# A change to a kernel

A Trainium2 kernel in raw Bass. Each change is traced through the code before it is run; then its result is given, and at the end why.

## The inputs

From the reference program:

~~~python
D_MODEL = 2048
BATCH = 1
SEQ = 256
DEPTH = 1
DEC_BATCH = 8
DEC_SEQ = 4
PAST_LEN = 1024
PAGE_SIZE = 128
HEAD_DIM_A = 128
N_HEADS_A = D_MODEL // 256
C_A = N_HEADS_A * HEAD_DIM_A
IDX_HEADS = 8
IDX_DIM = 64
TOPK_MAX = 256
Q_BLOCK = 32
HEAD_B = 64
N_HEADS_B = D_MODEL // 128
C_B = N_HEADS_B * HEAD_B
D_DECAY = 64
D_AAA = 64
D_GATE = 160
LNX_EPS = 64e-5
D_FF = -(-8 * D_MODEL // (3 * 256)) * 256
ROPE_THETA = 500000.0
ROPE_FRACTION = 4
NORM_EPS = 1e-6
COLS_A = [C_A, C_A, C_A, IDX_HEADS * IDX_DIM, IDX_DIM, IDX_HEADS, D_MODEL, D_MODEL]
COLS_B = [C_B, C_B, C_B, D_DECAY, D_AAA, D_GATE]
N_IN_A = 3 * C_A + IDX_HEADS * IDX_DIM + IDX_DIM + IDX_HEADS + 2 * D_MODEL
N_IN_B = 3 * C_B + D_DECAY + D_AAA + D_GATE
kernel_name = 'hybrid_dsa_rwkv7_decoder_step'
~~~

The reference program's inputs, by name, type and shape:

~~~text
x_prompt: float32 [1, 256, 2048]
x_sample: float32 [8, 4, 2048]
cache_k: float32 [1, 80, 128, 8, 128]
cache_v: float32 [1, 80, 128, 8, 128]
cache_kidx: float32 [1, 80, 128, 64]
state_wkv: float32 [1, 8, 16, 64, 64]
state_shift: float32 [1, 8, 2048]
page_table: int32 [8, 8]
g_mix: float32 [1, 2048]
w_in: float32 [1, 2048, 11112]
mu_b: float32 [1, 3360]
w0: float32 [1, 1024]
w2: float32 [1, 64, 1024]
a0: float32 [1, 1024]
a2: float32 [1, 64, 1024]
g2: float32 [1, 160, 1024]
k_k: float32 [1, 1024]
k_a: float32 [1, 1024]
r_k: float32 [1, 16, 64]
lnx_w: float32 [1, 1024]
lnx_b: float32 [1, 1024]
w_pa: float32 [1, 1024, 2048]
w_pb: float32 [1, 1024, 2048]
w_o: float32 [1, 2048, 2048]
g_ffn: float32 [1, 2048]
w_gate: float32 [1, 2048, 5632]
w_up: float32 [1, 2048, 5632]
w_down: float32 [1, 5632, 2048]
g_final: float32 [2048]
~~~

## The kernel

This version passes the check below. Parts that the changes do not touch are left out, as marked.

~~~python
from contextlib import ExitStack
import numpy as np
import concourse.bass as bass
from concourse import mybir
F32 = mybir.dt.float32
F32R = mybir.dt.float32r
I32 = mybir.dt.int32
ALU = mybir.AluOpType
ACT = mybir.ActivationFunctionType
AX = mybir.AxisListType
P = 128
DM, SEQ, NB, NS, PAST, PAGE = 2048, 256, 8, 4, 1024, 128
NSAMP = NB * NS
NT = SEQ + NSAMP
NX = NT + NB
KT = DM // P
HA, DH = 8, 128
IH, IDIM = 8, 64
HB, DB = 16, 64
CT = HB * DB // P
DFF = 5632
FT = DFF // P
FQ = FT // 4
NPG = PAST // PAGE
CH = 32
NCH = SEQ // CH
TOPK_P, TOPK_S = 64, 256
POOL = (NB * NPG) + (NB * NPG) // 4
EPS, LNX_EPS = 1e-6, 64e-5
SCALE = DH ** -0.5
WI_SCALE = IH ** -0.5 * IDIM ** -0.5
NEG, TAKEN = -1e30, -3e38
E_HALF = float(np.exp(-0.5))
U_SMALL, U_RKV, U_IDX, U_QKV, U_GA, U_MIX, U_O, U_FF = 0, 3, 27, 33, 57, 73, 105, 121
U_DOWN = U_FF + 2 * FT
U_END = U_DOWN + 4 * KT
CONST = {}
# ... lines 38 to 44 left out
NCONST = _at
PRM = {}
# ... lines 47 to 51 left out
NPRM = _at
def constants():
    c = np.zeros((P, NCONST), np.float32)
    def put(name, a):
        at, w = CONST[name]
        c[: a.shape[0], at:at + a.shape[1]] = a
# ... lines 58 to 60 left out
    pos = np.concatenate([np.arange(SEQ), np.tile(PAST + np.arange(NS), NB)]).astype(np.float32)
    for name, d, reps in (("A", DH, 1), ("I", IDIM, 2)):
# ... lines 63 to 74 left out
        put("cos" + name, np.tile(cos, (reps, 1)))
        put("sin" + name, np.tile(sin, (reps, 1)))
    s, t = np.arange(CH)[:, None], np.arange(CH)[None, :]
    put("gmask", np.tile(np.concatenate([s < t, s <= t], 1).astype(np.float32), (4, 1)))
# ... lines 79 to 87 left out
    put("pick", np.tile(np.eye(NSAMP), (4, 1)))
    put("keep", np.tile((np.arange(SEQ) % CH != 0).astype(np.float32), (P, 1)))
    return c
def program(nc, wst, wdn, xT, cst_d, prm_d, lora_d, kT_d, v_d, ki_d, wkv_d, pt_d, o_y, o_k, o_v, o_ki, o_wkv,
            o_shift, o_wkvs):
    with ExitStack() as ctx:
        offset = {}
        def sb(name, shape, dt=F32):
            offset[name] = (nc.sbuf_base + 31) // 32 * 32
            return ctx.enter_context(nc.sbuf_tensor(name, shape, dt))
        sems = {}
        def sem(name):
            if name not in sems:
                sems[name] = ctx.enter_context(nc.semaphore(name))
            return sems[name]
# ... lines 103 to 105 left out
        ar = sb("arena", [P, 35520])
        ptab = sb("ptab", [1, NB * NPG], I32)
        small = sb("small", [P, 1420])
        def c_(name):
            at, w = CONST[name]
            return cst[:, at:at + w]
        def p_(name, j, n=1):
            at, w = PRM[name]
            return prm[:, at + j:at + j + n]
        def area(at, *shape):
            n = int(np.prod(shape))
            v = ar[:, at:at + n]
            if len(shape) == 2:
                v = v.rearrange("p (a b) -> p a b", b=shape[1])
            if len(shape) == 3:
                v = v.rearrange("p (a b c) -> p a b c", b=shape[1], c=shape[2])
            return v
        R, K, VP = area(0, CT, NT), area(2304, CT, NT), area(4608, CT, CH + NT)
        V = VP[:, :, CH:]
        AA, DEC, KK, BV = area(7168, CT, NT), area(9472, CT, NT), area(11776, CT, NT), area(14080, CT, NT)
        ARt, BKt = area(16384, NCH, CT, 64), area(20480, NCH, CT, 64)
        Q, KA, VA = area(24576, HA, NT), area(26880, HA, NT), area(29184, HA, NT)
        QK = area(24576, 2 * HA, NT)
        QI, KI, WI = area(31488, 4, NT), area(32640, NT), area(32928, NT)
        IDXT = area(31488, 5, NT)
        YT = area(33216, CT, NT)
        RSTD = area(33216, NT)
        XT = area(16384, KT, NT)
        SQ = area(0, KT, NT)
        PV = area(20480 + 1024, 2, NT)
        LORA = area(20480 + 1024 + 2 * NT, 1024)
        SW = area(20480 + 2048 + 2 * NT, NT)
        DIF = area(20480 + 2048 + 3 * NT, NT)
        RK = area(0, 2 * CT, NT)
        LAST = area(16384 + 4608, KT, 1 + NB)
        ROPI, ROPT = area(0, 2, NT), area(22528, 2, NT)
        D0, D1 = area(16384, CT, SEQ), area(16384 + SEQ * CT, CT, SEQ)
        PD, PI = area(24576, CT, SEQ), area(26880, CT, SEQ)
        RW = area(29184, 2, HB * DB)
        SCP = area(0, 2, SEQ)
        SCS = area(512, PAST + NS)
        RL = area(1540, PAST + NS)
        RL2 = area(1540, 2, SEQ)
        SC4 = area(2568, PAST + NS)
        KIB = area(16384, 2, PAST)
        sm_at = [0]
        def sml(*shape):
            n = int(np.prod(shape))
            v = small[:, sm_at[0]:sm_at[0] + n]
            sm_at[0] += n
            if len(shape) == 2:
                v = v.rearrange("p (a b) -> p a b", b=shape[1])
            if len(shape) == 3:
                v = v.rearrange("p (a b c) -> p a b c", b=shape[1], c=shape[2])
            return v
        SG = sml(2, NT)
        MP = sml(2, SEQ)
        ps = [ctx.enter_context(nc.psum_tensor(f"ps{i}", [P, 512], F32)) for i in range(8)]
        rows_d = nc.dram_tensor("sample_rows", (6, NSAMP, HB * DB), F32)
        arbk_d = nc.dram_tensor("chunk_ar_bk", (2, NCH, P, CT * 64), F32)
        gram_d = nc.dram_tensor("gram", (NCH, P, CT * 64), F32)
        inv_d = nc.dram_tensor("inverse", (NCH, 2, CH, CT, CH), F32)
        sc_d = nc.dram_tensor("sample_scores", (NSAMP, PAST + NS), F32)
        yrow_d = nc.dram_tensor("sample_y", (NSAMP, HB * DB), F32)
        WR, WS = sml(2, IH), sml(NSAMP)
        QS, WSB = sml(2, NSAMP), sml(2, NS)
        M8 = sml(3, 8)
        PC = sml(CT, NCH)
        ROWMAX, ROWSUM = sml(2, 1), sml(2, 1)
        GS = area(24576, 2, CT * 64)
        GL, TI, TMP = area(18432, CH, CH), area(19456, CH, CH), area(20480, CH, CH)
        SAR, SBK = area(16384, CT, 64), area(16896, CT, 2, 64)
        SGR, STI = area(17920, CT, 64), area(18432, CT, CH)
        SV = area(18688, CT, 2, 64)
        UV, XS, BR = area(19712, CT, 64), area(20224, CT, 64), area(20736, CT, 64)
        ST = area(22528, CT, 64)
        RP, RD = 48, 16
        S2, TA = area(9472, RP, DB), area(12544, RP, DB)
        S3, TB = area(2304, RD, DB), area(3328, RD, DB)
        SR = area(31488, 6, NS, 64)
        SY, SA, SB = area(15616, NS, 64), area(15872, RP), area(15936, RD)
        YR = area(22528 + 512, HB * DB)
        GA = area(0, KT, NT)
        OA = area(4608, HA, NT)
        VR = area(2304, 2, HA * DH)
        VS = area(29184, HA * DH)
        G2 = area(9472, 2, 1024)
        YM, YD, Y2 = area(11520, CT, NT), area(13824, CT, NT), area(11520, CT, NT)
        PS_, PP = area(16384, 2, SEQ), area(16896, 2, SEQ)
        PT = area(17408, 2, 2, P)
        KP, VG = area(7168, NPG, HA * P), area(7168 + 8192, NPG, HA * P)
        QZ = area(23552, HA * 36)
        QZH = area(23552, HA, NSAMP)
        SEL, PICK = area(23840, NSAMP), area(23872, NSAMP)
        MXC, NMR, NMX = area(23904, 1), area(23905, NSAMP), area(23937, 1)
        SUMC, RCP = area(23938, 1), area(23939, 1)
        MSK0 = area(21248, 4, 2 * P + NSAMP)
        MSK = area(30208, 4, 2 * P + NSAMP)
        ER, PTS = area(31488, 2 * P + NSAMP), area(31776, 3, P)
        OR = area(32160, HA * DH)
        SGB, T1, T2 = area(29696, 2, NT), area(30272, 2, NT), area(30848, 2, NT)
        SQ2 = area(0, KT, NT)
        X1 = XF = hT[:, :, 0:NT]
        def over(name, base, at, shape, dt=F32R):
            return nc.alloc_sbuf_tensor_at(name, shape, dt, offset=offset[base] + 4 * at)
        W_HI = over("weights_hi", "arena", 30208, [P, 2, KT * P])
        W_LO = over("weights_lo", "ring", 0, [P, 4, KT * P])
        H_HI, H_LO = over("h_hi", "arena", 25600, [P, KT, NT]), over("h_lo", "hT", 0, [P, KT, NX])
        A_HI, A_LO = over("act_hi", "arena", 0, [P, FT, NT]), over("act_lo", "arena", FT * NT, [P, FT, NT])
        SIL, UG = over("silu_out", "arena", 34304, [P, 2, NT], F32), over("product", "arena", 34880, [P, 2, NT], F32)
        MW_HI, MH_HI = (over("mix_weights_hi", "arena", 11776, [P, 2, KT * P]),
                        over("mix_h_hi", "arena", 7168, [P, KT, NT]))
        OA_HI, OA_LO = over("oa_hi", "arena", 15872, [P, HA, NT]), over("oa_lo", "arena", 4608, [P, HA, NT])
        OB_HI, OB_LO = over("ob_hi", "arena", 18176, [P, CT, NT]), over("ob_lo", "arena", 33216, [P, CT, NT])
        MX_HI, MX_LO = over("mixed_hi", "arena", 20480, [P, KT, NT]), over("mixed_lo", "arena", 25088, [P, KT, NT])
        W_HI1 = over("first_weights_hi", "arena", 24576, [P, 2, KT * P])
        H_HI1, H_LO1 = (over("first_h_hi", "arena", 7168, [P, KT, NX]),
                        over("first_h_lo", "arena", 7168 + KT * NX, [P, KT, NX]))
        x1_d = nc.dram_tensor("residual", (P, KT, NT), F32)
        block = ctx.enter_context(nc.Block())
        class Chain:
            def __init__(self, eng, name):
                self.eng, self.sem, self.n, self.off = eng, sem(name), 0, 0
            def __call__(self, ins):
                ins.then_inc(self.sem, 1)
                self.n += 1
                self.eng.wait_ge(self.sem, self.off + self.n)
            def enter(self, turn, per):
                self.n0, self.per, self.off = self.n, per, turn * per
            def leave(self, turns):
                assert self.n - self.n0 == self.per, (self.n - self.n0, self.per)
                self.n, self.off = self.n0 + self.per * turns, 0
        def settle(eng):
            eng.sem_inc(sem("settled"), 1)
        def bc(a, shape):
            return a.unsqueeze(len(a.shape)).broadcast_to(shape)
        def recurrence(tt, ch, t, state, tmp, sums, r0, n, total):
            shape = [P, n, DB]
            def row(a):
                return SR[:, a, bass.ds(t, 1), :].broadcast_to(shape)
            ch(tt(tmp, state, row(4), ALU.mult))
            total(tmp, sums.unsqueeze(2))
            ch(tt(state, state, row(1), ALU.mult))
            ch(tt(tmp, sums.unsqueeze(2).broadcast_to(shape), row(5), ALU.mult))
            ch(tt(state, state, tmp, ALU.subtract))
            ch(tt(tmp, SR[:, 3, bass.ds(t, 1), r0:r0 + n].rearrange("p a n -> p n a").broadcast_to(shape), row(2),
                  ALU.mult))
            ch(tt(state, state, tmp, ALU.add))
            ch(tt(tmp, state, row(0), ALU.mult))
            total(tmp, SY[:, bass.ds(t, 1), r0:r0 + n].rearrange("p a n -> p n a"))
        @block.sync
        def _(sp):
            sp.dma_start(XT, xT[:, :, 0:NT]).then_inc(sem("x_in"), 16)
            sp.dma_start(cst[:, :], cst_d).then_inc(sem("const_in"), 16)
            sp.dma_start(prm[:, :], prm_d).then_inc(sem("const_in"), 16)
            sp.dma_start(hT[:, :, NT:NX], xT[:, :, NT:NX]).then_inc(sem("const_in"), 16)
            sp.dma_start(ptab[:, :], pt_d).then_inc(sem("const_in"), 16)
            sp.dma_start(LORA, lora_d[0]).then_inc(sem("lora_in"), 16)
            def unit(slot, u):
                sp.dma_start(ring[:, slot].rearrange("p k c -> p (k c)"),
                             wst[bass.ds(u, 1)].rearrange("a p n -> p (a n)")).then_inc(sem(f"w_in{slot}"), 16)
            def down_unit(slot, u):
                sp.dma_start(ring[:, slot].rearrange("p k c -> p (k c)")[:, 0:FQ * P],
                             wdn[bass.ds(u, 1)].rearrange("a p n -> p (a n)")).then_inc(sem(f"w_in{slot}"), 16)
            def units(a, b, load, shift=0):
                turns = (b - a) // 4
                if turns:
                    with sp.Fori(0, turns) as i:
                        for s in range(4):
                            sp.wait_ge(sem("unit_read"), i * 4 + (a + s - 3))
                            load((a + s) % 4, i * 4 + (a + s - shift))
                for u in range(a + 4 * turns, b):
                    sp.wait_ge(sem("unit_read"), u - 3)
                    load(u % 4, u - shift)
            for u in range(4):
                unit(u, u)
            units(4, U_GA + 12, unit)
            def k_page(b, p):
                page = sp.value_load(ptab[0:1, bass.ds(b * NPG + p, 1)], min_val=0, max_val=POOL - 1)
                sp.dma_start(KP[:, p], kT_d[bass.ds(page, 1)].rearrange("a p n -> p (a n)")).then_inc(
                    sem(f"k_in{p // 4}"), 16)
            def v_page(b, p):
                page = sp.value_load(ptab[0:1, bass.ds(b * NPG + p, 1)], min_val=0, max_val=POOL - 1)
                sp.dma_start(VG[:, p], v_d[bass.ds(page, 1)].rearrange("a p n -> p (a n)")).then_inc(
                    sem(f"v_in{p // 4}"), 16)
            sp.wait_ge(sem("ob_done"), CT // 2)
            for p in range(NPG):
                k_page(0, p)
            sp.wait_ge(sem("oa_prompt"), 2 * HA)
            sp.wait_ge(sem("wkv_out"), 16)
            for p in range(NPG):
                v_page(0, p)
            with sp.Fori(0, NB - 1) as b:
                sp.wait_ge(sem("ss_done"), b + 1)
                settle(sp)
                for p in range(NPG):
                    k_page(b + 1, p)
                sp.wait_ge(sem("pv_done"), b + 1)
                settle(sp)
                for p in range(NPG):
                    v_page(b + 1, p)
            units(U_GA + 20, U_DOWN, unit)
            units(U_DOWN, U_END, down_unit, U_DOWN)
            sp.wait_ge(sem("y_done"), 1)
            sp.dma_start(o_y, SQ2).then_inc(sem("y_out"), 16)
            sp.wait_ge(sem("y_out"), 16)
            for name, n in (("shift_out", 1), ("v_out", 1), ("k_out", 1), ("ki_out", 1), ("wkv_out", 1),
                            ("wkvs_out", 2)):
                sp.wait_ge(sem(name), 16 * n)
        @block.tensor
        def _(pe):
            mm, tr = nc.tensor.matmul, nc.tensor.transpose
            ident, ones, blk = c_("ident"), c_("ones"), c_("blk")
            def arrived(u0, s, i):
                pe.wait_ge(sem(f"w_in{(u0 + s) % 4}"), i * 16 + 16 * ((u0 + s) // 4 + 1))
            def tile(u0, s, i, rhs, n, k0=0, k1=KT):
                u = i * 4 + (u0 + s)
                if k0 == 0:
                    arrived(u0, s, i)
                    pe.wait_ge(sem("bank_free"), u + 1)
                slot, out = (u0 + s) % 4, ps[(u0 + s) % 2][:, 0:n]
                for k in range(k0, k1):
                    ins = mm(out, ring[:, slot, k, :], rhs(k), start=(k == 0), stop=(k == KT - 1))
                if k1 == KT:
                    ins.then_inc(sem("unit_read"), 1)
            def tiles(u0, u1, rhs, n):
                pe.wait_ge(sem("bank_free"), u0 + 2)
                turns = (u1 - u0) // 4
                if turns > 1:
                    with pe.Fori(0, turns) as i:
                        for s in range(4):
                            tile(u0, s, i, rhs, n)
                else:
                    turns = 0
                for u in range(u0 + 4 * turns, u1):
                    tile(u, 0, 0, rhs, n)
            def first_unit(u0, s, i):
                u = i * 4 + (u0 + s)
                pe.wait_ge(sem("first_split"), u + 1)
                pe.wait_ge(sem("bank_free"), u + 1)
                slot, out = (u0 + s) % 4, ps[(u0 + s) % 2][:, 0:NX]
                for k in range(KT):
                    if k % 4 == 0 and u0 + s == 0:
                        pe.wait_ge(sem("first_h_split"), k // 4 + 1)
                    w = slice(k * P, (k + 1) * P)
                    mm(out, W_HI1[:, (u0 + s) % 2, w], H_HI1[:, k, :], start=(k == 0), stop=False)
                    mm(out, W_HI1[:, (u0 + s) % 2, w], H_LO1[:, k, :], start=False, stop=False)
                    ins = mm(out, W_LO[:, slot, w], H_HI1[:, k, :], start=False, stop=(k == KT - 1))
                ins.then_inc(sem("unit_read"), 1)
            h_tok = (lambda k: hT[:, k, 0:NT])
            def total_squares(n, src):
                for k in range(KT):
                    if k % 4 == 0:
                        pe.wait_ge(sem("squares"), 4 * n + k // 4 + 1)
                    ins = mm(ps[7][:, 0:NT], ones, src[:, k, :], start=(k == 0), stop=(k == KT - 1))
                ins.then_inc(sem("squares_summed"), 1)
            pe.sem_inc(sem("bank_free"), 2)
            pe.sem_inc(sem("chunk_done"), 1)
            pe.wait_ge(sem("const_in"), 64)
            total_squares(0, SQ)
            for u in range(3):
                first_unit(u, 0, 0)
            with pe.Fori(0, (U_IDX - U_RKV) // 4) as i:
                for s in range(4):
                    first_unit(U_RKV, s, i)
            pe.wait_ge(sem("lora_in"), 16)
            pe.wait_ge(sem("act_stage"), 1)
# ... lines 373 to 379 left out
            for j in range(CT):
# ... lines 381 to 383 left out
                mm(ps[2 + j % 4][:, 0:NT], blk, BV[:, j, :], start=True, stop=True).then_inc(sem("norm"), 1)
            tiles(U_IDX, U_QKV, h_tok, NT)
            pe.wait_ge(sem("dve_stage"), 2)
            pe.wait_ge(sem("norm_out"), CT)
# ... lines 388 to 393 left out
            for a, src in enumerate((R, DEC, K, V, KK, BV)):
                if a >= 2:
                    pe.wait_ge(sem("rows_out"), 2 * (a - 1))
# ... lines 397 to 399 left out
                ins.then_inc(sem("rows"), 1)
            pe.wait_ge(sem("bank_free"), U_QKV + 2)
            for j in range(5):
                if j >= 2:
# ... lines 404 to 412 left out
            pe.wait_ge(sem("rows_out"), 12)
            for c in range(NCH):
                if c >= 2:
                    pe.wait_ge(sem("gram_out"), c - 1)
                for h in range(HB):
                    at, j = 64 * (h % 2), h // 2
                    ins = mm(ps[2 + c % 2][at:at + 64, j * 64:(j + 1) * 64],
                             BKt[at:at + 64, c, j, :], ARt[at:at + 64, c, j, :], start=True, stop=True)
                ins.then_inc(sem("gram"), 1)
            pe.wait_ge(sem("gram_out"), NCH)
            pe.wait_ge(sem("wi_out"), 1)
# ... lines 424 to 431 left out
            with pe.Fori(0, NB // 2) as i:
                for s in range(2):
                    pe.wait_ge(sem(f"ki_in{s}"), i * (16 * NPG) + 16 * NPG)
                    pe.wait_ge(sem("qs_done"), i * 2 + (s + 1))
                    pe.wait_ge(sem("sidx_relu"), i * 6 + 3 * (s + 1))
                    for half in range(2):
                        mm(ps[2 + half][0:NSAMP, :], QS[:, s, :], KIB[:, s, half * 512:(half + 1) * 512],
                           start=True, stop=True)
                    mm(ps[4][0:NSAMP, 0:NS], QS[:, s, :], KI[:, bass.ds(i * 2 * NS + (SEQ + s * NS), NS)],
                       start=True, stop=True).then_inc(sem("sidx"), 1)
                    pe.wait_ge(sem("sidx_relu"), i * 6 + 3 * (s + 2))
                    pe.wait_ge(sem("sc_out"), i * 2 + (s + 1))
                    settle(pe)
                    for half in range(2):
                        mm(ps[5 + half][0:NS, :], WSB[0:NSAMP, s, :], RL[0:NSAMP, half * 512:(half + 1) * 512],
                           start=True, stop=True)
                    mm(ps[7][0:NS, 0:NS], WSB[0:NSAMP, s, :], RL[0:NSAMP, PAST:PAST + NS],
                       start=True, stop=True).then_inc(sem("sidx_sum"), 1)
            tiles(U_QKV, U_GA, h_tok, NT)
            pe.wait_ge(sem("bank_free"), U_GA + 2)
            pe.wait_ge(sem("sc_out"), NB + 1)
            with pe.Fori(0, HA) as i:
# ... lines 454 to 458 left out
            def chunk(i, s):
                n = i * 4 + s
                tile(U_GA, s, i, h_tok, NT, 0, 4)
                pe.wait_ge(sem("sbk_in"), i * 128 + 32 * (s + 1))
                pe.wait_ge(sem("sv_done"), 2 * n + 2)
                settle(pe)
                for j in range(CT):
                    tr(ps[4 + j // 4][:, (j % 4) * P:(j % 4 + 1) * P], SBK[:, j].rearrange("p a n -> p (a n)"), ident)
# ... lines 467 to 469 left out
                ins.then_inc(sem("turned"), 1)
                tile(U_GA, s, i, h_tok, NT, 4, 8)
                pe.wait_ge(sem("sgr_in"), i * 64 + 16 * (s + 1))
                pe.wait_ge(sem("sar_in"), i * 64 + 16 * (s + 1))
                pe.wait_ge(sem("turned_out"), 4 * n + 4)
                pe.wait_ge(sem("state"), n + 1)
                settle(pe)
                def x_out(h):
                    at, j = 64 * (h % 2), h // 2
                    return at, j, ps[2][at:at + CH, j * 64:(j + 1) * 64]
# ... lines 480 to 487 left out
                ins.then_inc(sem("x_done"), 1)
                tile(U_GA, s, i, h_tok, NT, 8, 11)
                pe.wait_ge(sem("sti_in"), i * 128 + 32 * (s + 1))
                pe.wait_ge(sem("x_out"), 2 * n + 2)
                pe.wait_ge(sem("br_out"), 4 * n + 4)
                settle(pe)
                for h in range(HB):
                    at, j = 64 * (h % 2), h // 2
                    ins = mm(ps[4][at:at + CH, j * 64:(j + 1) * 64], STI[at:at + CH, j, :], XS[at:at + CH, j, :],
                             start=True, stop=True)
                ins.then_inc(sem("u_done"), 1)
                tile(U_GA, s, i, h_tok, NT, 11, 13)
                pe.wait_ge(sem("u_out"), 2 * n + 2)
                pe.wait_ge(sem("y_out_of_bank"), n + 1)
                settle(pe)
                for h in range(HB):
                    at, j = 64 * (h % 2), h // 2
# ... lines 505 to 514 left out
                ins.then_inc(sem("chunk_done"), 1)
                tile(U_GA, s, i, h_tok, NT, 13, KT)
            with pe.Fori(0, 2) as i:
                for s in range(4):
# ... lines 519 to 528 left out
            def pscore(n):
                qt, h = n // HA, n % HA
                if n >= 2:
                    pe.wait_ge(sem("ps_out"), n - 1)
                mm(ps[2 + n % 2][:, 0:SEQ], Q[:, h, qt * P:(qt + 1) * P], KA[:, h, 0:SEQ],
                   start=True, stop=True).then_inc(sem("ps_done"), 1)
            def pturn(n):
                pe.wait_ge(sem("pp_done"), n + 1)
                if n >= 2:
                    pe.wait_ge(sem("pt_out"), n - 1)
                for k in range(2):
                    ins = tr(ps[4 + n % 2][:, k * P:(k + 1) * P], PP[:, n % 2, k * P:(k + 1) * P], ident)
                ins.then_inc(sem("pt_done"), 1)
            def pvalue(n):
                qt, h = n // HA, n % HA
                pe.wait_ge(sem("pt_out"), n + 1)
                if n >= 2:
                    pe.wait_ge(sem("oa_prompt"), n - 1)
                for k in range(2):
                    ins = mm(ps[6 + n % 2][:, 0:P], VR[:, k, h * P:(h + 1) * P], PT[:, n % 2, k, :],
                             start=(k == 0), stop=(k == 1))
                ins.then_inc(sem("pv_prompt"), 1)
            def y_turn(n):
                if n == 0:
                    pe.wait_ge(sem("yrow_in"), 16)
                    pe.wait_ge(sem("bank_free"), U_GA + 10)
                    for j in range(CT):
                        ins = tr(ps[1][:, j * NSAMP:(j + 1) * NSAMP], YR[0:NSAMP, j * P:(j + 1) * P],
# ... lines 557 to 592 left out
            def sequence(i, s):
# ... lines 594 to 597 left out
                for a in range(2):
                    pe.wait_ge(sem(f"k_in{a}"), i * 256 + 64 * (s + 1))
                settle(pe)
                for j in range(4):
                    mm(ps[2][32 * j:32 * j + 32, 0:2 * P + NSAMP], SEL[0:NSAMP, :], MSK[0:NSAMP, j, :],
# ... lines 603 to 611 left out
                ins.then_inc(sem("ss_done"), 1)
                tile(U_GA + 8, s, i, h_tok, NT, 0, 4)
                pe.wait_ge(sem("mx_done"), n + 1)
                tr(ps[3][0:1, 0:P], MXC, ident).then_inc(sem("mxT"), 1)
                tile(U_GA + 8, s, i, h_tok, NT, 4, 7)
                pe.wait_ge(sem("nm_done"), n + 1)
                settle(pe)
                for j in range(4):
                    ins = mm(ps[3][32 * j:32 * j + 32, P:P + 1], NMR[0:1, :], ones[0:1, 0:1], start=True, stop=True)
                ins.then_inc(sem("mb"), 1)
                tile(U_GA + 8, s, i, h_tok, NT, 7, 12)
                pe.wait_ge(sem("ex_done"), n + 2)
                for half in range(2):
# ... lines 625 to 629 left out
                ins.then_inc(sem("den"), 1)
                tile(U_GA + 8, s, i, h_tok, NT, 12, KT)
                pe.wait_ge(sem("pts_done"), n + 1)
                for c in range(2):
# ... lines 634 to 656 left out
            def mix_three(out, u, k, hi, lo, start, stop):
                w = slice(k * P, (k + 1) * P)
                mm(out, MW_HI[:, (u - U_MIX) % 2, w], hi, start=start, stop=False)
                mm(out, MW_HI[:, (u - U_MIX) % 2, w], lo, start=False, stop=False)
                return mm(out, W_LO[:, u % 4, w], hi, start=False, stop=stop)
# ... lines 662 to 692 left out
            def three(out, u, k, hi, lo, start, stop):
                w = slice(k * P, (k + 1) * P)
                mm(out, W_HI[:, (u - U_FF) % 2, w], hi, start=start, stop=False)
                mm(out, W_HI[:, (u - U_FF) % 2, w], lo, start=False, stop=False)
                return mm(out, W_LO[:, u % 4, w], hi, start=False, stop=stop)
# ... lines 698 to 721 left out
        def _(act):
            fn = nc.scalar.activation
            ch = Chain(act, "act_chain")
            def squares(src, dst):
                for q in range(4):
                    fn(dst[:, 4 * q:4 * q + 4, :], src[:, 4 * q:4 * q + 4, :], ACT.Square).then_inc(sem("squares"), 1)
            def first_high(u, i=0, per=0):
                act.wait_ge(sem(f"w_in{u % 4}"), i * (4 * per) + 16 * (u // 4 + 1))
                fn(W_HI1[:, u % 2], ring[:, u % 4].rearrange("p k c -> p (k c)"), ACT.Copy).then_inc(
                    sem("first_high"), 1)
# ... lines 732 to 741 left out
            def previous(u, par):
                act.wait_ge(sem("unit_read"), u + 1)
                act.wait_ge(sem("bank_free"), u + 1)
                bank, pv = ps[par], PV[:, par, :]
                now = bank[:, SEQ:NT].rearrange("p (b t) -> p b t", t=NS)
                out = pv[:, SEQ:NT].rearrange("p (b t) -> p b t", t=NS)
                fn(pv[:, 1:SEQ], bank[:, 0:SEQ - 1], ACT.Copy).then_inc(sem("previous"), 1)
                fn(out[:, :, 1:NS], now[:, :, 0:NS - 1], ACT.Copy).then_inc(sem("previous"), 1)
                fn(out[:, :, 0:1], bank[:, NT:NX].rearrange("p (b t) -> p b t", t=1), ACT.Copy).then_inc(
                    sem("previous"), 1)
# ... lines 752 to 787 left out
                       ACT.Copy).then_inc(sem("rows_out"), 1)
# ... lines 789 to 796 left out
            with act.Fori(0, NB // 2) as i:
                ch.enter(i, 4)
                for s in range(2):
# ... lines 800 to 804 left out
                    fn(WSB[0:NSAMP, s, :], WS[0:NSAMP, bass.ds(i * 2 * NS + s * NS, NS)], ACT.Copy).then_inc(
                        sem("qs_done"), 1)
                    act.wait_ge(sem("sidx"), b + 1)
                    for half in range(2):
                        fn(RL[0:NSAMP, half * 512:(half + 1) * 512], ps[2 + half][0:NSAMP, :], ACT.Relu).then_inc(
# ... lines 810 to 813 left out
            for par in range(2):
                act.wait_ge(sem(f"rows_stored{par}"), 16 * 3)
                act.wait_ge(sem(f"gram_stored{par}"), 16 * NCH // 2)
            act.wait_ge(sem("arbk_stored"), 32)
            qkv = area(24576, 3 * HA, NT)
            with act.Fori(0, 6) as i:
                for s in range(4):
                    act.wait_ge(sem("unit_read"), i * 4 + (U_QKV + s + 1))
                    fn(qkv[:, bass.ds(i * 4 + s, 1), :].rearrange("p a n -> p (a n)"), ps[(U_QKV + s) % 2][:, 0:NT],
                       ACT.Copy).then_inc(sem("bank_free"), 1)
            act.wait_ge(sem("bank_free"), U_GA + 2)
            act.dma_start(o_v, VA).then_inc(sem("v_out"), 16)
            act.wait_ge(sem("rope_out"), 2 + 2 * HA)
# ... lines 827 to 829 left out
            def stage_b(c):
                for a in range(2):
                    act.dma_start(SBK[:, :, a, :], arbk_d[1][bass.ds(c, 1)].rearrange(
                        "a p (j n) -> p (a j) n", n=64)).then_inc(sem("sbk_in"), 16)
                for a in range(2):
                    fn(SV[:, :, a, :], VP[:, :, bass.ds(c * CH, 2 * CH)], ACT.Copy).then_inc(sem("sv_done"), 1)
            def stage_inverse(c):
                for a in range(2):
                    act.dma_start(STI[64 * a:64 * a + CH].rearrange("p a b -> p (a b)"),
                                  inv_d[bass.ds(c, 1), a].rearrange("a s j t -> s (a j t)")).then_inc(
                        sem("sti_in"), 16)
            def stage_a(c):
                act.dma_start(SAR.rearrange("p a b -> p (a b)"),
                              arbk_d[0][bass.ds(c, 1)].rearrange("a p n -> p (a n)")).then_inc(sem("sar_in"), 16)
                act.dma_start(SGR.rearrange("p a b -> p (a b)"),
                              gram_d[bass.ds(c, 1)].rearrange("a p n -> p (a n)")).then_inc(sem("sgr_in"), 16)
            def chunk(i, s):
# ... lines 847 to 864 left out
                stage_a(nxt)
                act.wait_ge(sem("unit_read"), n + (U_GA + 1))
                fn(GA[:, bass.ds(n, 1), :].rearrange("p a n -> p (a n)"), ps[(U_GA + s) % 2][:, 0:NT],
                   ACT.Copy).then_inc(sem("bank_free"), 1)
            act.sem_inc(sem("y_out_of_bank"), 1)
# ... lines 870 to 907 left out
            def mix_high(u, i=0):
                act.wait_ge(sem(f"w_in{u % 4}"), i * 16 + 16 * (u // 4 + 1))
                fn(MW_HI[:, (u - U_MIX) % 2], ring[:, u % 4].rearrange("p k c -> p (k c)"), ACT.Copy).then_inc(
                    sem("mix_w_high"), 1)
            def sequence(i, s):
# ... lines 913 to 920 left out
                fn(ER, ps[2][:, 0:2 * P + NSAMP], ACT.Exp, bias=NMX, accum_out=SUMC).then_inc(sem("ex_done"), 1)
                act.wait_ge(sem("unit_read"), n + (U_GA + 9))
                fn(GA[:, bass.ds(n + 8, 1), :].rearrange("p a n -> p (a n)"), ps[(U_GA + s) % 2][:, 0:NT],
                   ACT.Copy).then_inc(sem("bank_free"), 1)
                slot = (U_GA + 12 + s) % 4
                act.dma_start(ring[:, slot].rearrange("p k c -> p (k c)"),
                              wst[bass.ds(i * 4 + (U_GA + 12 + s), 1)].rearrange("a p n -> p (a n)")).then_inc(
                    sem(f"w_in{slot}"), 16)
                if n == NB - 1:
# ... lines 930 to 938 left out
            QZD = QZ.rearrange("p (h x) -> p h x", x=36)[:, :, 0:NS]
# ... lines 940 to 969 left out
            def high(u, i=0, per=0, n=KT * P):
                act.wait_ge(sem(f"w_in{u % 4}"), i * (4 * per) + 16 * (u // 4 + 1))
                fn(W_HI[:, (u - U_FF) % 2, 0:n], ring[:, u % 4].rearrange("p k c -> p (k c)")[:, 0:n],
                   ACT.Copy).then_inc(sem("w_high"), 1)
# ... lines 974 to 982 left out
            def product(i, t, n=KT * P):
                act.wait_ge(sem("unit_read"), i * 4 + (U_FF + 2 * t + 1))
                high(U_FF + 2 * t + 2, i, 4, n)
                act.wait_ge(sem("ff_free"), i * 2 + (t + 1))
                fn(SIL[:, t, :], ps[2 * t][:, 0:NT], ACT.Silu).then_inc(sem("silu"), 1)
                act.wait_ge(sem("unit_read"), i * 4 + (U_FF + 2 * t + 2))
                high(U_FF + 2 * t + 3, i, 4, n)
                act.wait_ge(sem("ff_free"), i * 2 + (t + 3))
                fn(A_HI[:, bass.ds(i * 2 + t, 1), :].rearrange("p a n -> p (a n)"), UG[:, t, :],
                   ACT.Copy).then_inc(sem("act_high"), 1)
# ... lines 993 to 1009 left out
        def _(dve):
# ... lines 1011 to 1013 left out
            def inv_rms(n):
                dve.wait_ge(sem("squares_summed"), n + 1)
                rstd = RSTD if n == 0 else SG[:, 0, :]
                ts(rstd, ps[7][:, 0:NT], 1.0 / DM, EPS, ALU.mult, ALU.add).then_inc(sem("mean_sq"), 1)
                dve.wait_ge(sem("root"), n + 1)
                ch(nc.vector.reciprocal(rstd, rstd))
            def normed(dst, src, g, k):
                return stt(dst[:, k, 0:NT], src[:, k, :], p_(g, k), RSTD if g == "g_mix" else SG[:, 0, :],
                           ALU.mult, ALU.mult)
# ... lines 1023 to 1025 left out
            def first_low(u, n):
                dve.wait_ge(sem("first_high"), n)
                raw = ring[:, u % 4].rearrange("p k c -> p (k c)")
                tt(W_LO[:, u % 4], raw, W_HI1[:, u % 2].bitcast(F32), ALU.subtract).then_inc(sem("first_split"), 1)
            def first_h_low(g):
                dve.wait_ge(sem("first_h_high"), g + 1)
                tt(H_LO1[:, 4 * g:4 * g + 4, :], hT[:, 4 * g:4 * g + 4, :],
                   H_HI1[:, 4 * g:4 * g + 4, :].bitcast(F32), ALU.subtract).then_inc(sem("first_h_split"), 1)
            first_low(0, 1)
            first_low(1, 2)
            dve.wait_ge(sem("const_in"), 64)
            inv_rms(0)
            for k in range(KT):
# ... lines 1039 to 1051 left out
            def mix(u, par, dst, rows=P):
                dve.wait_ge(sem("previous"), u * 3 + 3)
                dve.wait_ge(sem("bank_free"), u + 2)
                bank = ps[par][:, 0:NT]
                ch(tt(DIF, PV[:, par, :], bank, ALU.subtract))
                mu = prm[:, bass.ds(u + PRM["mu"][0], 1)]
                stt(dst, DIF[0:rows], mu[0:rows], bank[0:rows], ALU.mult, ALU.add).then_inc(sem("bank_free"), 1)
            def flat(a):
                return a.rearrange("p a n -> p (a n)")
# ... lines 1061 to 1096 left out
            def chunks(a):
                return a[:, :, 0:SEQ].rearrange("p j (c t) -> p c j t", t=CH)
# ... lines 1099 to 1128 left out
            for c in range(NCH):
                dve.wait_ge(sem("gram"), c + 1)
                if c >= 2:
                    dve.wait_ge(sem(f"gram_stored{c % 2}"), 16 * (c // 2))
# ... lines 1133 to 1146 left out
            def scores_out(b):
                dve.wait_ge(sem("sidx_sum"), b + 1)
                for half in range(2):
                    ch(cp(SC4[0:NS, half * 512:(half + 1) * 512], ps[5 + half][0:NS, :]))
                tt(SC4[0:NS, PAST:], ps[7][0:NS, 0:NS], c_("negblk")[0:NS, 0:NS], ALU.add).then_inc(sem("sc_out"), 1)
# ... lines 1152 to 1167 left out
            with dve.Fori(0, TOPK_P // 8) as i:
                ch.enter(i, 4)
                for qt in range(2):
                    settle(dve)
                    ch(nc.vector.max(out=M8[:, qt, :], in_=SCP[:, qt, :]))
                    settle(dve)
                    ch(nc.vector.match_replace(out=SCP[:, qt, :], in_to_replace=M8[:, qt, :], in_values=SCP[:, qt, :],
                                               imm_value=TAKEN))
# ... lines 1176 to 1180 left out
            with dve.Fori(0, TOPK_S // 8) as i:
                ch.enter(i, 2)
                settle(dve)
                ch(nc.vector.max(out=M8[0:NSAMP, 2, :], in_=scs))
                settle(dve)
                ch(nc.vector.match_replace(out=scs, in_to_replace=M8[0:NSAMP, 2, :], in_values=scs, imm_value=TAKEN))
            ch.leave(TOPK_S // 8)
# ... lines 1188 to 1193 left out
            def reduced(x, out):
                ch(red(out, x, AX.X, ALU.add))
# ... lines 1196 to 1296 left out
            def select(b):
                tt(SEL[0:NSAMP], c_("dmask")[0:NSAMP], c_("oneseq")[0:NSAMP, bass.ds(b, 1)].broadcast_to(
                    [NSAMP, NSAMP]), ALU.mult).then_inc(sem("sel_done"), 1)
            select(0)
            def mix_low(u, n):
                dve.wait_ge(sem("mix_w_high"), n)
                raw = ring[:, u % 4].rearrange("p k c -> p (k c)")
                tt(W_LO[:, u % 4], raw, MW_HI[:, (u - U_MIX) % 2].bitcast(F32), ALU.subtract).then_inc(
                    sem("mix_w_split"), 1)
# ... lines 1306 to 1320 left out
            def attended(b):
                dve.wait_ge(sem("pv_done"), b + 1)
                cp(OR[:, 0:512], ps[5][:, :]).then_inc(sem("or_done"), 1)
                dve.wait_ge(sem("os_done"), b + 1)
                cp(OA[:, :, bass.ds(b * NS + SEQ, NS)], ps[7][:, 0:NSAMP].rearrange("p (h t) -> p h t", t=NS)).then_inc(
                    sem("oa_out"), 1)
# ... lines 1327 to 1361 left out
            def residual(i, s):
                dve.wait_ge(sem("unit_read"), i * 4 + (U_O + s + 1))
                x = flat(X1[:, bass.ds(i * 4 + s, 1), :])
                tt(x, x, ps[s % 2][:, 0:NT], ALU.add).then_inc(sem("o_free"), 1)
            with dve.Fori(0, KT // 4 - 1) as i:
                for s in range(4):
                    mix_low(U_O + s + 2, i * 4 + (2 * KT + s + 3))
                    residual(i, s)
            for s in range(4):
                if s < 2:
                    mix_low(U_FF + s - 2, 3 * KT + s - 1)
                residual(KT // 4 - 1, s)
            def low(u, n, at, m=KT * P):
                dve.wait_ge(sem("w_high"), n)
                raw = ring[:, u % 4].rearrange("p k c -> p (k c)")[:, 0:m]
                tt(W_LO[:, u % 4, 0:m], raw, W_HI[:, at, 0:m].bitcast(F32), ALU.subtract).then_inc(sem("w_split"), 1)
            low(U_FF, 1, 0)
            low(U_FF + 1, 2, 1)
            dve.wait_ge(sem("o_free"), 2 + KT)
            inv_rms(1)
            def h_low(g):
                dve.wait_ge(sem("h_high"), g + 1)
                tt(H_LO[:, 4 * g:4 * g + 4, 0:NT], hT[:, 4 * g:4 * g + 4, 0:NT],
                   H_HI[:, 4 * g:4 * g + 4, :].bitcast(F32), ALU.subtract).then_inc(sem("h_split"), 1)
            dve.wait_ge(sem("x1_out"), 16 * 4)
            for k in range(KT):
                ins = normed(hT, X1, "g_ffn", k)
                if k % 4 == 3:
                    ins.then_inc(sem("h_done"), 1)
                else:
                    ch(ins)
                if k in (7, 11, 15):
                    h_low(k // 4 - 1)
            h_low(3)
            dve.sem_inc(sem("ff_free"), 2)
            dve.sem_inc(sem("act_lo"), 2)
            def product(i, t, n=KT * P):
                low(U_FF + 2 * t + 2, i * 4 + (2 * t + 3), 0, n)
                low(U_FF + 2 * t + 3, i * 4 + (2 * t + 4), 1, n)
                dve.wait_ge(sem("silu"), i * 2 + (t + 1))
                dve.wait_ge(sem("act_lo"), i * 2 + (t + 1))
                dve.wait_ge(sem("unit_read"), i * 4 + (U_FF + 2 * t + 2))
                tt(UG[:, t, :], SIL[:, t, :], ps[2 * t + 1][:, 0:NT], ALU.mult).then_inc(sem("ff_free"), 1)
                dve.wait_ge(sem("act_high"), i * 2 + (t + 1))
                tt(flat(A_LO[:, bass.ds(i * 2 + t, 1), :]), UG[:, t, :],
                   flat(A_HI[:, bass.ds(i * 2 + t, 1), :]).bitcast(F32), ALU.subtract).then_inc(
                    sem("act_lo"), 1)
            with dve.Fori(0, FT // 2 - 1) as i:
                for t in range(2):
                    product(i, t)
            product(FT // 2 - 1, 0)
            product(FT // 2 - 1, 1, FQ * P)
            dve.sem_inc(sem("down_free"), 2)
            dve.wait_ge(sem("x1_in"), 16)
            with dve.Fori(0, KT // 2 - 1) as i:
                for t in range(2):
                    for q in range(4):
                        low(U_DOWN + q + 2, i * 8 + (2 * FT + 4 * t + q + 3), q % 2, FQ * P)
                    dve.wait_ge(sem("unit_read"), i * 8 + (U_DOWN + 4 * t + 4))
                    x = flat(XF[:, bass.ds(i * 2 + t, 1), :])
                    tt(x, x, ps[t][:, 0:NT], ALU.add).then_inc(sem("down_free"), 1)
            for t in range(2):
                for u in range(U_END - 8 + 4 * t, min(U_END - 4 + 4 * t, U_END - 2)):
                    low(u + 2, u + 3 - U_FF, u % 2 ^ 1, FQ * P)
                dve.wait_ge(sem("unit_read"), U_END - 4 + 4 * t)
                x = XF[:, KT - 2 + t, :]
                tt(x, x, ps[t][:, 0:NT], ALU.add).then_inc(sem("down_free"), 1)
            dve.wait_ge(sem("down_free"), 2 + KT)
            inv_rms(2)
            for k in range(KT):
                ins = normed(SQ2, XF, "g_final", k)
                if k < KT - 1:
                    ch(ins)
            ins.then_inc(sem("y_done"), 1)
        @block.gpsimd
        def _(pool):
            tt = nc.gpsimd.tensor_tensor
            ch = Chain(pool, "pool_chain")
            pool.wait_ge(sem("h_done"), 1)
            pool.dma_start(o_shift, LAST).then_inc(sem("shift_out"), 16)
            for a in range(6):
                pool.wait_ge(sem("rows_out"), 2 * (a + 1))
                pool.dma_start(rows_d[a], RW[0:NSAMP, a % 2, :]).then_inc(sem(f"rows_stored{a % 2}"), 16)
            pool.wait_ge(sem("dve_stage"), 3)
            for a, src in enumerate((ARt, BKt)):
                pool.dma_start(arbk_d[a].rearrange("c p n -> p c n"),
                               src.rearrange("p c j n -> p c (j n)")).then_inc(sem("arbk_stored"), 16)
            pool.wait_ge(sem("rope_idx_out"), 5)
            pool.dma_start(o_ki, KI[0:IDIM, :]).then_inc(sem("ki_out"), 16)
            for c in range(NCH):
                pool.wait_ge(sem("gram_out"), c + 1)
                pool.dma_start(gram_d[c], GS[:, c % 2, :]).then_inc(sem(f"gram_stored{c % 2}"), 16)
            def ki_pages(b, s):
                for p in range(NPG):
                    page = pool.value_load(ptab[0:1, bass.ds(b * NPG + p, 1)], min_val=0, max_val=POOL - 1)
                    pool.dma_start(KIB[:, s, p * P:(p + 1) * P], ki_d[bass.ds(page, 1)].rearrange(
                        "a p n -> p (a n)")).then_inc(sem(f"ki_in{s}"), 16)
            pool.wait_ge(sem("arbk_stored"), 32)
            pool.wait_ge(sem("const_in"), 64)
            ki_pages(0, 0)
            ki_pages(1, 1)
            for par in range(2):
                pool.wait_ge(sem(f"gram_stored{par}"), 16 * NCH // 2)
            for c in range(NCH):
                for a in range(2):
                    at = c * HB + a * CT
                    pool.dma_start(GL[at:at + CT], gram_d[c, 64 * a:64 * a + CH, :].rearrange(
                        "s (j t) -> j s t", t=64)[:, :, 0:CH]).then_inc(sem("gl_in"), 16)
            def store_scores(b):
                pool.wait_ge(sem("sc_out"), b + 2)
                pool.dma_start(sc_d[bass.ds(b * NS, NS), :], SC4[0:NS, :]).then_inc(sem("sc_stored"), 16)
            with pool.Fori(0, NB // 2 - 1) as i:
                for s in range(2):
                    store_scores(i * 2 + s)
                    ki_pages(i * 2 + (s + 2), s)
            store_scores(NB - 2)
            store_scores(NB - 1)
            pool.wait_ge(sem("sc_stored"), 16 * NB)
            pool.dma_start(SCS[0:NSAMP, :], sc_d[:, :]).then_inc(sem("scs_in"), 16)
            for par in range(2):
                pool.wait_ge(sem(f"rows_stored{par}"), 16 * 3)
            pool.wait_ge(sem("ki_out"), 16)
            for b in range(NB):
                for a in range(6):
                    pool.dma_start(SR[b * HB:(b + 1) * HB, a], rows_d[a, b * NS:(b + 1) * NS, :].rearrange(
                        "t (h j) -> h t j", j=DB)).then_inc(sem("sr_in"), 16)
            pool.wait_ge(sem("dve_stage"), 4)
            for c in range(NCH):
                for a in range(2):
                    at = c * HB + a * CT
                    pool.dma_start(inv_d[c, a].rearrange("s j t -> j s t"), TI[at:at + CT]).then_inc(
                        sem("inv_stored"), 16)
            pool.wait_ge(sem("sr_in"), 16 * 6 * NB)
            def halve(x, out):
                w = DB // 2
                while w > 1:
                    ch(tt(x[:, :, 0:w], x[:, :, 0:w], x[:, :, w:2 * w], ALU.add))
                    w //= 2
                ch(tt(out, x[:, :, 0:1], x[:, :, 1:2], ALU.add))
            pool.dma_start(S3, wkv_d[:, RP:, :]).then_inc(sem("s3_in"), 16)
            pool.dma_start(S2, wkv_d[:, 0:RP, :]).then_inc(sem("s2_in"), 16)
            pool.wait_ge(sem("s2_in"), 16)
            with pool.Fori(0, NS) as t:
                ch.enter(t, 19)
                recurrence(tt, ch, t, S2, TA, SA, 0, RP, halve)
            ch.leave(NS)
            pool.dma_start(o_wkvs[:, 0:RP, :], S2).then_inc(sem("wkvs_out"), 16)
            pool.wait_ge(sem("wkvs_out"), 16)
            pool.dma_start(G2[:, 0, :], lora_d[1]).then_inc(sem("g2_in"), 16)
            pool.dma_start(G2[0:32, 1, :], lora_d[2, 0:32]).then_inc(sem("g2_in"), 16)
            pool.wait_ge(sem("s3_done"), 2)
            pool.dma_start(o_wkvs[:, RP:, :], S3).then_inc(sem("wkvs_out"), 16)
            for b in range(NB):
                pool.dma_start(yrow_d[b * NS:(b + 1) * NS, :].rearrange("t (h j) -> h t j", j=DB),
                               SY[b * HB:(b + 1) * HB]).then_inc(sem("yrow_stored"), 16)
            pool.wait_ge(sem("yrow_stored"), 16 * NB)
            pool.wait_ge(sem("rope_out"), 2 + 2 * HA)
            pool.dma_start(YR[0:NSAMP], yrow_d[:, :]).then_inc(sem("yrow_in"), 16)
            pool.wait_ge(sem("state"), NCH + 1)
            pool.dma_start(o_wkv, ST).then_inc(sem("wkv_out"), 16)
            pool.wait_ge(sem("oa_out"), NB + 1)
            pool.wait_ge(sem("qb_done"), NB + 1)
            pool.wait_ge(sem("unit_read"), U_O - 1)
            pool.dma_start(X1, xT[:, :, 0:NT]).then_inc(sem("x_again"), 16)
            for g in range(4):
                pool.wait_ge(sem("o_free"), 2 + 4 * (g + 1))
                pool.dma_start(x1_d[:, 4 * g:4 * g + 4, :], X1[:, 4 * g:4 * g + 4, :]).then_inc(sem("x1_out"), 16)
            pool.wait_ge(sem("x1_out"), 16 * 4)
            pool.wait_ge(sem("unit_read"), U_DOWN)
            pool.dma_start(XF, x1_d[:, :, :]).then_inc(sem("x1_in"), 16)
def kernel(**inputs):
    import concourse.bacc as _bacc
    from concourse.bass_utils import run_bass_kernel_spmd as _run
    a = {k: np.asarray(v) for k, v in inputs.items()}
    f32 = np.float32
    def tiles_of(w):
        k, n = w.shape
        return w.reshape(k // P, P, n // P, P).transpose(2, 1, 0, 3).reshape(n // P, P, -1)
    def cols(v):
        return v.reshape(-1, P).T
    w_in = a["w_in"][0]
    n_in_a = w_in.shape[1] - 3360
    wa, wb = w_in[:, :n_in_a], w_in[:, n_in_a:]
    def padded(w, n):
        return np.concatenate([w, np.zeros((w.shape[0], n - w.shape[1]), f32)], 1)
    small = padded(wb[:, 3072:], 3 * P)
    ki, wi = wa[:, 3584:3648], wa[:, 3648:3656]
    idx = np.concatenate([wa[:, 3072:3584], ki, ki, padded(wi, P)], 1)
    ga, gb = wa[:, 3656:5704], wa[:, 5704:]
    pa, pb = tiles_of(a["w_pa"][0]), tiles_of(a["w_pb"][0])
    mixu = np.stack([tiles_of(gb), np.concatenate([pa, pb], 2)], 1).reshape(2 * KT, P, -1)
    ffu = np.stack([tiles_of(a["w_gate"][0]), tiles_of(a["w_up"][0])], 1).reshape(2 * FT, P, -1)
    wst = np.concatenate([tiles_of(small), tiles_of(wb[:, :3072]), tiles_of(idx), tiles_of(wa[:, :3072]), tiles_of(ga),
                          mixu, tiles_of(a["w_o"][0]), ffu], 0)
    wd = a["w_down"][0].reshape(4, FQ, P, KT, P).transpose(3, 0, 2, 1, 4).reshape(4 * KT, P, FQ * P)
    x = np.concatenate([a["x_prompt"][0], a["x_sample"].reshape(NSAMP, DM), a["state_shift"][0]], 0)
    xT = x.T.reshape(KT, P, NX).transpose(1, 0, 2)
    mu = a["mu_b"][0]
    mu = np.concatenate([mu[3072:], np.zeros(3 * P - 288, f32), mu[:3072]])
    prm = np.concatenate([cols(a["g_mix"]), cols(a["g_ffn"]), cols(a["g_final"]), cols(mu)]
                         + [cols(a[n]) for n in ("w0", "a0", "k_k", "k_a", "r_k", "lnx_w", "lnx_b")], 1)
    g2 = a["g2"][0]
    lora = np.stack([np.concatenate([a["w2"][0], a["a2"][0]], 0), g2[:P],
                     np.concatenate([g2[P:], np.zeros((2 * P - 160, 1024), f32)], 0)], 0)
    kT = a["cache_k"][0].transpose(0, 3, 2, 1).reshape(POOL, P, HA * P)
    vc = a["cache_v"][0].reshape(POOL, P, HA * P)
    kic = a["cache_kidx"][0].transpose(0, 2, 1)
    kic = np.concatenate([kic, kic], 1)
# ... lines 1570 to 1576 left out
    for name, v in ins.items():
        v = np.ascontiguousarray(v)
        arrays[f"in_{name}"] = v
        args.append(nc.dram_tensor(f"in_{name}", v.shape, mybir.dt.from_np(v.dtype), kind="ExternalInput").ap())
    for name, shape in outs.items():
        args.append(nc.dram_tensor(f"out_{name}", shape, F32, kind="ExternalOutput").ap())
# ... lines 1583 to 1596 left out
~~~

## The check

Each version is built for the chip and then run in the instruction-level simulator with its race detector on. The run must end, and the outputs must be finite and agree with the reference within bounds. A version can fail by a data race, a semaphore race, a deadlock, NaN or inf, wrong values, a read of memory that it has not written, or a refusal by the build. The simulator fills memory that was never written with NaN and refuses most reads of bytes that still belong to an earlier tile. The race detector takes semaphore waits and drains, with what follows from them, as order. Queue order serves between TensorE's matmuls and transposes, except in the row-tile case below; on another engine it does not order a compute instruction's write after an earlier compute instruction's read, whatever the distance. It also counts as data races, when nothing orders them, two engines on one PSUM bank and 32-partition quadrant, reads included; two matmuls from different row tiles of one tiling mode into one bank and quadrant; and two Pool instructions in which different Q7 cores both read or both write the same 16 partitions, the cores being counted from each operand's start partition. A wait on an engine's compute instruction covers its earlier compute instructions. Most reads of SBUF or PSUM bytes last written under another tensor's name are refused, padding included.

## Change 1, to the kernel above

~~~diff
--- before.py
+++ after.py
@@ -279,7 +279,23 @@
                     load(u % 4, u - shift)
             for u in range(4):
                 unit(u, u)
-            units(4, U_GA + 12, unit)
+            units(4, U_QKV + 4, unit)
+            def ki_pages(b, s):
+                for p in range(NPG):
+                    page = sp.value_load(ptab[0:1, bass.ds(b * NPG + p, 1)], min_val=0, max_val=POOL - 1)
+                    sp.dma_start(KIB[:, s, p * P:(p + 1) * P], ki_d[bass.ds(page, 1)].rearrange(
+                        "a p n -> p (a n)")).then_inc(sem(f"ki_in{s}"), 16)
+            sp.wait_ge(sem("const_in"), 64)
+            sp.wait_ge(sem("arbk_stored"), 32)
+            for s in range(2):
+                sp.wait_ge(sem("gram"), 2 * (s + 1))
+                ki_pages(s, s)
+            with sp.Fori(0, NB // 2 - 1) as i:
+                for s in range(2):
+                    sp.wait_ge(sem("sidx"), i * 2 + (s + 1))
+                    settle(sp)
+                    ki_pages(i * 2 + (s + 2), s)
+            units(U_QKV + 4, U_GA + 12, unit)
             def k_page(b, p):
                 page = sp.value_load(ptab[0:1, bass.ds(b * NPG + p, 1)], min_val=0, max_val=POOL - 1)
                 sp.dma_start(KP[:, p], kT_d[bass.ds(page, 1)].rearrange("a p n -> p (a n)")).then_inc(
@@ -1451,15 +1467,6 @@
             for c in range(NCH):
                 pool.wait_ge(sem("gram_out"), c + 1)
                 pool.dma_start(gram_d[c], GS[:, c % 2, :]).then_inc(sem(f"gram_stored{c % 2}"), 16)
-            def ki_pages(b, s):
-                for p in range(NPG):
-                    page = pool.value_load(ptab[0:1, bass.ds(b * NPG + p, 1)], min_val=0, max_val=POOL - 1)
-                    pool.dma_start(KIB[:, s, p * P:(p + 1) * P], ki_d[bass.ds(page, 1)].rearrange(
-                        "a p n -> p (a n)")).then_inc(sem(f"ki_in{s}"), 16)
-            pool.wait_ge(sem("arbk_stored"), 32)
-            pool.wait_ge(sem("const_in"), 64)
-            ki_pages(0, 0)
-            ki_pages(1, 1)
             for par in range(2):
                 pool.wait_ge(sem(f"gram_stored{par}"), 16 * NCH // 2)
             for c in range(NCH):
@@ -1470,12 +1477,8 @@
             def store_scores(b):
                 pool.wait_ge(sem("sc_out"), b + 2)
                 pool.dma_start(sc_d[bass.ds(b * NS, NS), :], SC4[0:NS, :]).then_inc(sem("sc_stored"), 16)
-            with pool.Fori(0, NB // 2 - 1) as i:
-                for s in range(2):
-                    store_scores(i * 2 + s)
-                    ki_pages(i * 2 + (s + 2), s)
-            store_scores(NB - 2)
-            store_scores(NB - 1)
+            with pool.Fori(0, NB) as b:
+                store_scores(b)
             pool.wait_ge(sem("sc_stored"), 16 * NB)
             pool.dma_start(SCS[0:NSAMP, :], sc_d[:, :]).then_inc(sem("scs_in"), 16)
             for par in range(2):
~~~

### Trace

1. Hunks, in order.
   - Hunk 1 (SP): `units(4, U_GA + 12, unit)` is split at `U_QKV + 4`. Between the halves go `ki_pages` (now SP `value_load` and DMAs into `KIB`), waits on `const_in`, `arbk_stored`, `gram` and `sidx`, and one `settle(sp)` per `sidx` wait. It touches `ptab`, `KIB`, `ki_in0/1`, `ring` and `w_in*`.
   - Hunk 2 (Pool): `ki_pages`, its first two calls and the waits `arbk_stored` 32 and `const_in` 64 are removed.
   - Hunk 3 (Pool): the loop mixing `store_scores` with `ki_pages` becomes `pool.Fori(0, NB)` over `store_scores`. It touches `SC4`, `sc_d`, `sc_out` and `sc_stored`.

2. Ring units. `U_QKV + 4` is 37 and `U_GA + 12` is 69.
   - First half: 33 units, 8 turns covering 4..35, then u = 36 in slot 0 after `unit_read` ≥ 33. First trip: u = 4, slot 0, wait 1. Middle trip i = 4, s = 2: u = 22, slot 2, wait 19. Last trip: u = 35, slot 3, wait 32.
   - Second half: 32 units, 8 turns, slots 1, 2, 3, 0. First: u = 37, wait 34. Last: i = 7, s = 3, u = 68, slot 0, wait 65.
   - Each unit keeps slot u % 4 and wait u − 3, so `w_in` sees the same sequence. Closed.

3. Does SP waiting in the middle starve PE? `unit_read` reaches 33 when `tiles(U_IDX, U_QKV, ...)` has read unit 32, before the gram loop. Units 33..36 are therefore requested before SP stops for `gram`. PE needs no unit beyond 36 until `tiles(U_QKV, U_GA, ...)`, which follows the index loop. SP's largest index wait is i = 2, s = 1: `sidx` ≥ 6. PE meets that with pages 0..5, and page 5 was requested after `sidx` ≥ 4. SP then requests pages for 7 and goes to u = 37, which needs unit 33 read. No cycle appears in the printed lines.

4. Is `KIB` free when SP writes it? `KIB = area(16384, 2, PAST)` covers words 16384..18431. `ARt = area(16384, NCH, CT, 64)` has 512 words a chunk, so slot 0 lies on chunks 0 and 1 and slot 1 on chunks 2 and 3.
   - `gram` is incremented by the last matmul of each chunk. The waits are 2 for slot 0 and 4 for slot 1, which cover exactly those PE readers.
   - `sp.wait_ge(sem("arbk_stored"), 32)` covers both DMAs that read `ARt` and `BKt`, and these come after `dve_stage` 3.
   - The early writes close on these two waits.

5. Slot reuse. For s = 0, i = 0, SP waits `sidx` ≥ 1 before loading sequence 2. PE increments `sidx` on the `ps[4]` matmul, after the two matmuls reading `KIB[:, 0]`, and PE matmuls complete in order. At i = 2, s = 1 the wait is 6, and sequence 5 has been read from slot 1 before sequence 7 lands. Closed.

6. Could `ki_in` be met by mixed increments? Each slot receives 8 × 16 = 128 per sequence. PE waits `i * (16 * NPG) + 16 * NPG`, the full total: 128, 256, 384, 512. The next eight DMAs on that semaphore are issued only after the matmul that follows the PE wait. The Trainium skill on DMA says only the full count means landed; the full count is used. Closed.

7. Is `ptab` readable by SP? `const_in` ≥ 64 is four DMAs of 16, the fourth being `ptab`. The `value_load` on SP has the form of `k_page`. The 2-D source and destination are those Pool used, without cast or transpose, so HWDGE suits them. Closed.

8. Score stores. Originally b runs 0..5 in the loop, then 6 and 7. The new loop gives b = 0..7, waiting `sc_out` ≥ b + 2: 2, 3, ..., 9. The dynamic slice `bass.ds(b * NS, NS)` has the same form as before. Total `sc_stored` remains 128. The DVE code that reuses `SC4` is partly left out; the store's own count and order are unchanged.

9. Which later Pool work relied on the removed waits? `const_in` served the Pool `value_load` of `ptab`, now gone from Pool. `arbk_stored` 32 also stood before the `GL` loads.
   - `GL = area(18432, CH, CH)` covers words 18432..19455. In `ARt` that is offset 2048..3071, chunks 4 and 5.
   - The store `pool.dma_start(arbk_d[a].rearrange(...), src.rearrange(...))` with src = `ARt` reads those bytes on all partitions.
   - The `GL` DMAs write 8 partitions each: at = 0, 8, ..., 120, together all 128.
   - Question: is the read by the first arbk DMA still ordered before these writes?

10. Pool's path after the change: arbk DMAs issued; `rope_idx_out` 5; `o_ki` issued; `gram_out` 1..8 with gram stores issued; `gram_stored0/1` ≥ 64; then the `GL` DMAs.
    - `gram_out` follows DVE's handling of `gram`, so it covers PE's reads of `ARt` but not the DMA's.
    - `gram_stored` counts the gram stores, which read `GS` at 24576 and are other DMAs.
    - SP's `arbk_stored` wait leads to `ki_in`, then PE's index loop, then `sidx` and `sc_out`. Pool first meets `sc_out` in `store_scores`, after the `GL` loop. ACT's printed `arbk_stored` wait is also after its index loop.
    - No printed wait before `GL` carries `arbk_stored` to Pool.

11. Does sharing the Pool queue supply the order? The Trainium skill on DMA engines says that two DMAs through the same engine are not ordered as to writes, that a later descriptor completing implies only that earlier reads on that one SDMA engine are finished, and that nothing orders DMAs across the 16 engines. The `arbk_d[0]` read and a `GL` write of 8 partitions split differently over the engines. The completion semaphore is the order available, and its wait is gone. Time normally lets the store finish first, so values may be right, but the detector asks for an order.

12. Could a left-out line supply it? The DVE gram loop and its surroundings are partly left out, so an unseen `arbk_stored` wait on DVE before `gram_out` cannot be ruled out. The printed start of that loop waits on `gram` and `gram_stored` only. PE's printed gram lines have no such wait either.

13. Remaining places. `TI` (19456) and `TMP` (20480) also lie on `ARt` and `BKt`; the `gl_in` chain that once carried `arbk_stored` no longer does, though the `sidx_sum` path may. `KIB` ends where `GL` begins, so the SP pages and the `GL` loads are disjoint.

14. Weighing. Ring order, slot reuse, semaphore totals and progress close. The fault is the `GL` load writing words 18432..19455 with nothing printed ordering it after the arbk store's read of them. It is met at the first `GL` DMA, on every schedule by the order relation. The forecast is a data race, with some doubt left by the unseen DVE lines.

Verdict before the run: it fails with a data race (chance of passing: 15 in 100).

### Result

The version passed the check. It also gave the right result on a Trainium2 chip.

## Why change 1 passed

A near version failed with a data race:

~~~text
RaceCondition: Single-core race (core 0)
WRITE(arena) without proper synchronization with prior op READ(arena) which is PE instruction #1497, but this WRITE is only synchronized with PE instructions through #1488. The current op is SDMA packets on HWDGE queue of SP (qSPDynamicHW) engines 0,1,2,3,4,5,6,7,8,9,10,11,12,13,14,15 (#43 on engine 0).
Prior Instruction I-1996 :  PE Matmult wait:S[rows_out]>=12 out=[dt.float32@ps2_set:[[512, 64], [1, 64]]] in=[dt.float32@arena_set+16384:[[35520, 64], [1, 64]], dt.float32@arena_set+20480:[[35520, 64], [1, 64]]] start_tensor_calc=True stop_tensor_calc=True tile_size=(64, 64) tile_position=(0, 0) 
[cut]
~~~

From that version to this one:

~~~diff
--- before.py
+++ after.py
@@ -288,6 +288,7 @@
             sp.wait_ge(sem("const_in"), 64)
             sp.wait_ge(sem("arbk_stored"), 32)
-            ki_pages(0, 0)
-            ki_pages(1, 1)
+            for s in range(2):
+                sp.wait_ge(sem("gram"), 2 * (s + 1))
+                ki_pages(s, s)
             with sp.Fori(0, NB // 2 - 1) as i:
                 for s in range(2):
~~~

The easiest place to break was the first load into `KIB`. Slot 0 starts at arena word 16384, on `ARt` chunks 0 and 1, and slot 1 covers chunks 2 and 3; PE reads those chunks in the gram matmuls. `arbk_stored` covers only the DMA reads. In the old kernel Pool passed `pool.wait_ge(sem("gram_out"), c + 1)` for all eight chunks before `ki_pages`. On SP, `sp.wait_ge(sem("gram"), 2 * (s + 1))` does that work: 2 covers chunks 0 and 1, and 4 covers chunks 2 and 3.

The near version lacked it. Its message names an SP DMA write against PE #1497, a matmul reading `arena_set+16384`, the first gram matmul, with PE ordered only through #1488.

The other risk is `GL` over chunks 4 and 5 after Pool's `arbk_stored` wait was removed. The DMA skill page says that when a later descriptor in one queue of one engine completes, an earlier one has finished reading. The gram stores follow the arbk stores on Pool's queue, SWDGE posts from all 16 engines, and Pool waits for both `gram_stored` totals of 64 before `GL`. That likely gave the order the detector accepted; no message isolates it.

The trace in hindsight. Step 11 went wrong. It stated that a later completion shows earlier reads finished on that engine, then dropped it because the arbk read and the `GL` write split differently over the engines. That split does not matter: `pool.wait_ge(sem(f"gram_stored{par}"), 16 * NCH // 2)` asks for the full count of four stores per parity, and the skill page says SWDGE posts from all 16 engines. The hazard is a write after a read, exactly what this rule covers.

Step 10 assumed that `gram_stored` speaks only for the gram stores, so the step missed that the `gram_stored` wait orders `GL` after the arbk reads. Step 13 carries the same gap to `TI` and `TMP`, though it leaves the `sidx_sum` path open. Step 14 rests on the gap: its statement that nothing printed orders the `GL` load after the arbk store's read is false, and so is the forecast. Putting the printed Pool issue order (arbk stores, gram stores, wait, `GL`) beside the page would have shown this before the run. Step 4 was right about `gram`, which the near version confirms.

To carry over. When DMAs move to another queue, list every reader that the old queue's waits covered. For a removed DMA wait, check whether the hazard is a write after a read and whether a full-count wait on a later DMA of the same SWDGE queue already shows that read finished.
